# A change to a kernel

A Trainium2 kernel in Tile. Each change is traced through the code before it is run; then its result is given, and at the end why.

## The inputs

From the reference program:

~~~python
D_MODEL = 2048
BATCH = 1
SEQ = 256
DEPTH = 1
N_MEM = 256
LRU_WIDTH = D_MODEL
LRU_BLOCKS = 16
LRU_BLOCK_DIM = LRU_WIDTH // LRU_BLOCKS
CONV_WIDTH = 4
LRU_C = 8.0
HEAD_DIM = 128
N_Q_HEADS = 16
N_KV_HEADS = 4
Q_GROUP = N_Q_HEADS // N_KV_HEADS
WINDOW = 128
BLOCK = 128
N_X_HEADS = 4
X_HEAD_DIM = D_MODEL // N_X_HEADS
D_FF = 4 * D_MODEL
N_BRANCH = 3
ROPE_THETA = 10000.0
EPS = 1e-6
SPLITS = (LRU_WIDTH, LRU_WIDTH, N_Q_HEADS * HEAD_DIM, N_KV_HEADS * HEAD_DIM,
          N_KV_HEADS * HEAD_DIM, N_X_HEADS * X_HEAD_DIM, N_BRANCH * D_MODEL)
kernel_name = 'hybrid_rglru_swa_memxattn_block'
~~~

The reference program's inputs, by name, type and shape:

~~~text
x: float32 [1, 256, 2048]
mem: float32 [1, 256, 2048]
positions: int32 [1, 256]
norm_mix_pre: float32 [1, 2048]
norm_mix_post: float32 [1, 2048]
norm_mem: float32 [1, 2048]
w_in: float32 [1, 2048, 15360]
b_gate: float32 [1, 6144]
conv_w: float32 [1, 4, 2048]
conv_b: float32 [1, 2048]
wr_f: float32 [1, 16, 128, 128]
br_f: float32 [1, 16, 128]
wi_f: float32 [1, 16, 128, 128]
bi_f: float32 [1, 16, 128]
lam_f: float32 [1, 2048]
wr_b: float32 [1, 16, 128, 128]
br_b: float32 [1, 16, 128]
wi_b: float32 [1, 16, 128, 128]
bi_b: float32 [1, 16, 128]
lam_b: float32 [1, 2048]
attn_sink: float32 [1, 16]
w_mem_kv: float32 [1, 2048, 4096]
w_br_lru: float32 [1, 2048, 2048]
w_br_attn: float32 [1, 2048, 2048]
w_br_mem: float32 [1, 2048, 2048]
w_out: float32 [1, 2048, 2048]
norm_mlp_pre: float32 [1, 2048]
norm_mlp_post: float32 [1, 2048]
w_up: float32 [1, 2048, 8192]
w_down: float32 [1, 8192, 2048]
~~~

## The kernel

This version passes the check below. Parts that the changes do not touch are left out, as marked.

~~~python
from collections import deque
from contextlib import ExitStack
import concourse.bass as bass
import concourse.tile as tile
from concourse import mybir
from concourse.masks import make_identity
F32 = mybir.dt.float32
F32R = mybir.dt.float32r
BF16 = mybir.dt.bfloat16
I32 = mybir.dt.int32
AF = mybir.ActivationFunctionType
ALU = mybir.AluOpType
AX = mybir.AxisListType
P = 128
S = 256
D = 2048
KT = D // P
HALF = KT * P // 2
NFF = 4
NCH = 344
NPAGE = 29
EPS = 1e-6
MAGIC = 12582912.0
INV_2PI_NUM = 15915494309189533576888376337251436203445964574046
INV_2PI_DEN = 10 ** 50
TWO_PI = 6.2831850051879883
VEC = {}
def _vec_layout():
    at = 0
# ... lines 30 to 37 left out
NVEC = _vec_layout()
def _pieces(bits, count):
    from fractions import Fraction
    rest = Fraction(INV_2PI_NUM, INV_2PI_DEN)
    out = []
    for _ in range(count):
        e = 0
        while abs(rest) * Fraction(2) ** e < 1:
            e += 1
        scale = Fraction(2) ** (e + bits - 1)
        c = Fraction(round(rest * scale)) / scale
        out.append(float(c))
        rest -= c
    return out
class Body:
    def __init__(self, tc, ctx, io):
        self.tc, self.nc, self.io = tc, tc.nc, io
        ec = ctx.enter_context
        self.const = ec(tc.tile_pool(name="const", bufs=1))
        self.wraw = ec(tc.tile_pool(name="wraw", bufs=5))
        self.wsp = ec(tc.tile_pool(name="wsp", bufs=4))
        self.pages = ec(tc.tile_pool(name="pages", bufs=NPAGE))
        self.tmp = ec(tc.tile_pool(name="tmp", bufs=6))
        self.small = ec(tc.tile_pool(name="small", bufs=6))
        self.pmm = ec(tc.tile_pool(name="pmm", bufs=4, space=bass.MemoryType.PSUM))
        self.psc = ec(tc.tile_pool(name="psc", bufs=2, space=bass.MemoryType.PSUM))
        self.ptp = ec(tc.tile_pool(name="ptp", bufs=1, space=bass.MemoryType.PSUM))
        self.pav = ec(tc.tile_pool(name="pav", bufs=1, space=bass.MemoryType.PSUM))
        self.plan = []
        self.held = {}
        self.bg = deque()
    def page_fp(self, name):
        return self.pages.tile([P, 4, S], F32, tag="pg", name=name)
    def page_act(self, name):
        return self.pages.tile([P, 2, 2 * S], F32R, tag="pg", name=name)
    def act(self, name):
        return [None] * 8, name
    def t1(self, name="t1", bufs=None):
        return self.tmp.tile([P, S], F32, tag="t1", name=name)
    def pump(self, n=1):
        for _ in range(n):
            if self.bg:
                self.bg.popleft()()
    def flush(self):
        while self.bg:
            self.bg.popleft()()
    def part(self, src, hi, lo):
        nc = self.nc
        raw = self.wraw.tile([P, HALF], F32, tag="raw", name="raw")
        nc.sync.dma_start(raw, src)
        nc.scalar.activation(hi, raw, AF.Copy)
        nc.vector.tensor_tensor(lo, raw, hi.bitcast(F32), op=ALU.subtract)
    def emit(self, c, h):
        if c >= NCH or (c, h) in self.held:
            return
        wh = self.wsp.tile([P, HALF], F32R, tag="wh", name="wh")
        wl = self.wsp.tile([P, HALF], F32R, tag="wl", name="wl")
        self.part(self.io["wall"][c][:, h * HALF:(h + 1) * HALF], wh, wl)
        self.held[c, h] = (wh, wl)
    def ahead(self):
        for h in range(2):
            self.emit(len(self.plan), h)
    def chunk(self, spec):
        c = len(self.plan)
        self.plan.append(spec)
        for h in range(2):
            self.emit(c, h)
        return [self.held.pop((c, h)) for h in range(2)]
    def mm(self, ps, w, act, k):
        nc = self.nc
        wh, wl = (x[:, (k % 8) * P:(k % 8 + 1) * P] for x in w[k // 8])
# ... lines 109 to 115 left out
    def proj(self, act, spec):
        w = self.chunk(spec)
        ps = self.pmm.tile([P, 2 * S], F32, tag="mm", name="ps")
        for k in range(KT):
            self.mm(ps, w, act, k)
        self.ahead()
        return ps
    def quad(self, act, specs):
        nc = self.nc
        ps = [self.pmm.tile([P, 2 * S], F32, tag="mm", name="ps") for _ in range(4)]
# ... lines 126 to 141 left out
    def proj_one(self, act, spec):
        nc = self.nc
        w = self.chunk(spec)
        ps = self.pmm.tile([P, 2 * S], F32, tag="mm", name="ps")
        o = ps[:, :S]
        for k in range(KT):
# ... lines 148 to 150 left out
            nc.tensor.matmul(o, wh, a[:, S:], start=False, stop=False)
            nc.tensor.matmul(o, wl, a[:, :S], start=False, stop=(k == KT - 1))
        self.ahead()
        return o
    def proj_tok(self, act, specs, pump=2):
        nc = self.nc
        pst = [self.pmm.tile([P, 512], F32, tag="mm", name="pst") for _ in range(2)]
        for ci, spec in enumerate(specs):
            w = self.chunk(spec)
            for kk in range(4):
                k = ci * 4 + kk
                wh, wl = (x[:, (kk % 2) * 512:(kk % 2 + 1) * 512] for x in w[kk // 2])
                a = act[k // 2][:, k % 2, :]
                for t in range(2):
                    xh = a[:, t * P:(t + 1) * P]
                    xl = a[:, S + t * P:S + (t + 1) * P]
                    nc.tensor.matmul(pst[t], xh, wh, start=(k == 0), stop=False)
                    nc.tensor.matmul(pst[t], xh, wl, start=False, stop=False)
                    nc.tensor.matmul(pst[t], xl, wh, start=False, stop=(k == KT - 1))
            self.ahead()
            self.pump(pump)
        return pst
    def ysum(self, ps, out, r=None):
        t = self.t1("evac")
        self.nc.scalar.activation(t, ps[:, S:2 * S], AF.Copy)
        self.nc.vector.tensor_tensor(out, ps[:, :S], t, op=ALU.add)
        if r is not None:
            self.nc.gpsimd.tensor_tensor(out, out, r, op=ALU.mult)
    def split(self, src, hi, lo):
        self.nc.scalar.activation(hi, src, AF.Copy)
        self.nc.vector.tensor_tensor(lo, src, hi.bitcast(F32), op=ALU.subtract)
    def hl(self, act, t):
        a = act[t // 2]
        return a[:, t % 2, :S], a[:, t % 2, S:]
    def v(self, name, i):
        at = VEC[name] + i
        return self.vec[:, at:at + 1]
    def setup(self):
        nc, io = self.nc, self.io
        c = self.const
        self.vec = c.tile([P, NVEC], F32, name="vec")
        nc.sync.dma_start(self.vec, io["vec"])
        self.ones = c.tile([P, P], F32, name="ones")
        nc.gpsimd.memset(self.ones, 1.0)
        self.eps = c.tile([P, 1], F32, name="eps")
        nc.gpsimd.memset(self.eps, EPS)
        self.sink = c.tile([P, 16], F32, name="sink")
        self.nsink = c.tile([P, 16], F32, name="nsink")
        self.pos = c.tile([P, S], I32, name="pos")
        self.freq = c.tile([P, 1], F32, name="freq")
        self.cosr = c.tile([P, S], F32, name="cosr")
        self.sinr = c.tile([P, S], F32, name="sinr")
        self.rate = c.tile([P, 2, 32], F32, name="rate")
    def setup_rest(self):
# ... lines 205 to 210 left out
        self.ident = c.tile([P, P], F32, name="ident")
        make_identity(nc, self.ident)
        self.identb = c.tile([P, P], BF16, name="identb")
        make_identity(nc, self.identb)
        self.masks = []
        for t in range(2):
            m = c.tile([P, P], BF16, name=f"mask{t}")
# ... lines 218 to 224 left out
    def rates(self):
        nc = self.nc
        at = VEC["lam_f"]
        lam = self.vec[:, at:at + 32]
        def sm(name):
            return self.const.tile([P, 32], F32, name=name)
# ... lines 231 to 233 left out
        nc.scalar.activation(z, al, AF.Exp, scale=-1.0)
# ... lines 235 to 246 left out
    def rotary_tasks(self):
        nc = self.nc
        V = nc.vector
        box = {}
        def begin():
            pg = self.page_fp("rot4")
            box["v"] = [pg[:, i, :] for i in range(4)]
            ang, lo, n, acc = box["v"]
            hi = self.page_act("roth")[:, 0, :S]
            box["hi"] = hi.bitcast(F32)
            V.tensor_copy(ang, self.pos)
            V.tensor_scalar(ang, ang, self.freq[:, 0:1], None, op0=ALU.mult)
            V.tensor_copy(hi, ang)
            V.tensor_tensor(lo, ang, hi.bitcast(F32), op=ALU.subtract)
            V.memset(acc, 0.0)
        def whole(name, x):
            def go():
                _, lo, n, acc = box["v"]
                src = box["hi"] if name == "hi" else lo
                V.tensor_scalar(n, src, x, MAGIC, op0=ALU.mult, op1=ALU.add)
                V.tensor_scalar(n, n, -MAGIC, None, op0=ALU.add)
                V.scalar_tensor_tensor(n, src, x, n, op0=ALU.mult, op1=ALU.subtract)
                V.tensor_tensor(acc, acc, n, op=ALU.add)
            return go
        def direct(name, xs):
            def go():
                acc = box["v"][3]
                src = box["hi"] if name == "hi" else box["v"][1]
                for x in xs:
                    V.scalar_tensor_tensor(acc, src, x, acc, op0=ALU.mult, op1=ALU.add)
            return go
        def wave(out, shift):
            def go():
                _, lo, n, acc = box["v"]
                if shift:
                    V.tensor_scalar(acc, acc, shift, None, op0=ALU.add)
                V.tensor_scalar(n, acc, MAGIC, None, op0=ALU.add)
                V.tensor_scalar(n, n, -MAGIC, None, op0=ALU.add)
                V.tensor_tensor(acc, acc, n, op=ALU.subtract)
                nc.scalar.activation(out, acc, AF.Sin, scale=TWO_PI)
                nc.gpsimd.tensor_tensor(out, out, self.rx, op=ALU.mult)
                if not shift:
                    nc.gpsimd.tensor_scalar(out[:64], out[:64], -1.0, None, op0=ALU.mult)
            return go
        c = _pieces(12, 5)
        return ([begin] + [whole("hi", x) for x in c[:3]] + [whole("lo", x) for x in c[:2]]
                + [direct("hi", c[3:]), direct("lo", c[2:4]), wave(self.sinr, 0.0), wave(self.cosr, 0.25)])
    def rstd(self, ps_half, name, bufs=1):
        nc = self.nc
        r = self.tmp.tile([P, S], F32, tag=name, name=name, bufs=bufs)
        nc.scalar.activation(r, ps_half, AF.Sqrt, scale=1.0 / D, bias=self.eps[:, 0:1])
        nc.vector.reciprocal(r, r)
        return r
    def bsum(self, *accs):
        ps = self.psc.tile([P, 2 * S], F32, tag="sc", name="bs")
        for i, a in enumerate(accs):
            self.nc.tensor.matmul(ps[:, :S], self.ones, a, start=(i == 0), stop=(i == len(accs) - 1))
        return ps[:, :S]
    def pair_sq(self, eng, accs, key, y):
        if key not in accs:
            pg = self.page_fp("sq" + key)
            accs[key], accs[key, "t"] = pg[:, 0:2, :], pg[:, 2:4, :]
            eng.tensor_tensor(accs[key], y, y, op=ALU.mult)
        else:
            sq, t = accs[key], accs[key, "t"]
            eng.tensor_tensor(t, y, y, op=ALU.mult)
            eng.tensor_tensor(sq, sq, t, op=ALU.add)
    def square_into(self, acc, y, first):
        nc = self.nc
        if first:
            nc.gpsimd.tensor_tensor(acc, y, y, op=ALU.mult)
        else:
            t = self.t1("sqr")
            nc.gpsimd.tensor_tensor(t, y, y, op=ALU.mult)
            nc.gpsimd.tensor_tensor(acc, acc, t, op=ALU.add)
    def scaled_split(self, src, gcol, hi, lo):
        self.nc.scalar.activation(hi, src, AF.Identity, scale=gcol)
        self.nc.vector.scalar_tensor_tensor(lo, src, gcol, hi.bitcast(F32), op0=ALU.mult, op1=ALU.subtract)
    def by_token(self, r, name):
        nc = self.nc
        col = self.const.tile([P, 2], F32, name=name)
        for t in range(2):
            ps = self.psc.tile([P, 2 * S], F32, tag="sc", name="rt")
            nc.tensor.transpose(ps[:, :P], r[:, t * P:(t + 1) * P], self.ident)
            nc.vector.tensor_copy(col[:, t:t + 1], ps[:, 0:1])
        return col
    def first_act(self):
        nc = self.nc
        hm, accs = [], {}
        pages = [self.page_fp("xp") for _ in range(4)]
# ... lines 337 to 346 left out
        self.accs = accs
        return hm
    def pair_rstd(self, accs, name):
        return self.rstd(self.bsum(*(accs[k][:, i, :] for k in "pd" if k in accs for i in range(2))), name)
    def mem_tasks(self, mn):
        nc = self.nc
        accs, box = {}, {}
        def load(g):
            def go():
                box[g] = self.page_fp("mp")
                nc.sync.dma_start(box[g], self.io["memT"][:, 4 * g:4 * g + 4, :])
                for i in range(2):
                    self.pair_sq(nc.gpsimd, accs, "p", box[g][:, 2 * i:2 * i + 2, :])
            return go
        def norm(k):
            def go():
                if k % 2 == 0:
                    mn.append(self.page_act("mn"))
                self.scaled_split(box[k // 4][:, k % 4, :], self.v("norm_mem", k), *self.hl(mn, k))
            return go
        def stat():
            self.rm = self.pair_rstd(accs, "rm")
            self.rmcol = self.by_token(self.rm, "rmcol")
        out = []
        for g in range(4):
            out.append(load(g))
            out += [norm(4 * g + i) for i in range(4)]
        return out + [stat]
    def lru_group(self, g, hm, ylru, pump):
        nc = self.nc
        xrp = self.tmp.tile([P, 4, 260], F32, tag="xrp", name="xrp", bufs=1)
        nc.gpsimd.memset(xrp[:, :, 0:1], 0.0)
        nc.gpsimd.memset(xrp[:, :, S + 1:S + 3], 0.0)
        xc = self.page_fp("xc")
        xca = [self.page_act("xca") for _ in range(2)]
        gl = self.page_fp("gl")
        def conv(b):
            n = 4 * g + b
            o = xc[:, b, :]
            nc.vector.tensor_scalar(o, xrp[:, b, 0:S], self.v("conv_w", n), self.v("conv_b", n),
                                    op0=ALU.mult, op1=ALU.add)
            for j in range(1, 4):
                nc.vector.scalar_tensor_tensor(o, xrp[:, b, j:j + S], self.v("conv_w", 16 * j + n), o,
                                               op0=ALU.mult, op1=ALU.add)
            self.split(o, *self.hl(xca, b))
        if g == 0:
            pss = self.quad(hm, [("T", "w_in", 0, c) for c in range(4)])
            self.rx = self.pair_rstd(self.accs, "rx")
            self.startup()
            for b in range(4):
                self.ysum(pss[b], xrp[:, b, 1:S + 1], self.rx)
                conv(b)
        else:
            for b in range(4):
                ps = self.proj(hm, ("F", "w_in", (4 * g + b) * P))
                self.ysum(ps, xrp[:, b, 1:S + 1], self.rx)
                conv(b)
                self.pump(pump)
        for b in range(4):
            ps = self.proj(hm, ("F", "w_in", D + (4 * g + b) * P))
            self.ysum(ps, gl[:, b, :], self.rx)
            self.pump(pump)
        rp = [self.page_fp("rp") for _ in range(2)]
        ip = [self.page_fp("ip") for _ in range(2)]
        tt = nc.gpsimd.tensor_tensor
        box = {}
        def gate_weights(i):
            def go():
                pair = [self.pages.tile([P, HALF], F32R, tag="pg", name="gw") for _ in range(2)]
                self.part(self.io["wgate"][g][:, i * HALF:(i + 1) * HALF], *pair)
                box["w", i] = pair
            return go
        def gates(b, d):
            def go():
                n = 4 * g + b
                gh, gw = box["w", b // 2]
                xh, xl = self.hl(xca, b)
                ps = self.psc.tile([P, 2, S], F32, tag="sc", name="gps")
                for m in range(2):
                    at = (b % 2) * 512 + (2 * d + m) * P
                    wh, wl = gh[:, at:at + P], gw[:, at:at + P]
                    nc.tensor.matmul(ps[:, m, :], wh, xh, start=True, stop=False)
                    nc.tensor.matmul(ps[:, m, :], wh, xl, start=False, stop=False)
                    nc.tensor.matmul(ps[:, m, :], wl, xh, start=False, stop=True)
                sfx = "fb"[d]
                nc.scalar.activation(rp[d][:, b, :], ps[:, 0, :], AF.Sigmoid, bias=self.v("br_" + sfx, n))
                nc.scalar.activation(ip[d][:, b, :], ps[:, 1, :], AF.Sigmoid, bias=self.v("bi_" + sfx, n))
            return go
        def decay(d, b):
            def go():
                if b == 0:
                    box["T", d] = self.page_fp("T")
                    tt(ip[d], ip[d], xc, op=ALU.mult)
                T = box["T", d]
                at = 16 * d + 4 * g + b
                nc.scalar.activation(T[:, b, :], rp[d][:, b, :], AF.Tanh, scale=self.rate[:, 0, at:at + 1])
                nc.scalar.activation(rp[d][:, b, :], rp[d][:, b, :], AF.Exp, scale=self.rate[:, 1, at:at + 1])
            return go
        def beta(d):
            def go():
                a2 = self.page_fp("a2")
                tt(a2, rp[d], rp[d], op=ALU.mult)
                T = box["T", d]
                nc.vector.scalar_tensor_tensor(T, a2, 1.0, T, op0=ALU.add, op1=ALU.mult)
            return go
        def root(d):
            def go():
                T = box["T", d]
                nc.scalar.activation(T, T, AF.Sqrt)
                tt(ip[d], ip[d], T, op=ALU.mult)
            return go
        def gelu():
            nc.scalar.activation(gl, gl, AF.Gelu_apprx_tanh)
        def scan(d, b):
            def go():
                a, u, h = rp[d][:, b, :], ip[d][:, b, :], box["T", d][:, b, :]
                if d:
                    a, u, h = a[:, S - 1::-1], u[:, S - 1::-1], h[:, S - 1::-1]
                nc.vector.tensor_tensor_scan(h, a, u, 0.0, op0=ALU.mult, op1=ALU.add)
            return go
        def merge(b2):
            def go():
                s = slice(2 * b2, 2 * b2 + 2)
                tf, tb = box["T", 0], box["T", 1]
                tt(tf[:, s, :], tf[:, s, :], tb[:, s, :], op=ALU.add)
                nc.vector.tensor_tensor(gl[:, s, :], gl[:, s, :], tf[:, s, :], op=ALU.mult)
                pg = self.page_act("ylru")
                ylru.append(pg)
                self.split(gl[:, s, :], pg[:, :, :S], pg[:, :, S:])
            return go
        for i in range(2):
            self.bg.append(gate_weights(i))
            self.bg.extend(gates(b, d) for b in (2 * i, 2 * i + 1) for d in range(2))
        self.bg.extend(decay(d, b) for d in range(2) for b in range(4))
        self.bg.extend([beta(0), beta(1), root(0), root(1), gelu])
        for b in range(4):
            self.bg.extend([scan(0, b), scan(1, b)])
        self.bg.extend([merge(0), merge(1)])
    def rope(self, act, spec, hi, lo):
        nc = self.nc
        ps = self.proj(act, spec)
        y = self.t1("ry")
        self.ysum(ps, y)
        w = self.tmp.tile([P, S], F32, tag="swap", name="swap", bufs=3)
        nc.gpsimd.dma_start(w[:64], y[64:])
        nc.gpsimd.dma_start(w[64:], y[:64])
        nc.gpsimd.tensor_tensor(y, y, self.cosr, op=ALU.mult)
        nc.gpsimd.tensor_tensor(w, w, self.sinr, op=ALU.mult)
        nc.gpsimd.tensor_tensor(y, y, w, op=ALU.add)
        self.split(y, hi, lo)
    def softmax(self, ps, scale, head=None):
        nc = self.nc
        sm = self.small
        mx = sm.tile([P, 2], F32, tag="mx", name="mx")
        nc.vector.reduce_max(mx, ps, axis=AX.X)
        if head is None:
            nc.vector.tensor_scalar(mx, mx, -scale, None, op0=ALU.mult)
        else:
            nc.vector.tensor_scalar(mx, mx, -scale, self.nsink[:, head:head + 1], op0=ALU.mult, op1=ALU.min)
        pr = self.tmp.tile([P, 2, S], F32, tag="pr", name="pr", bufs=3)
        den = sm.tile([P, 2], F32, tag="den", name="den")
        for t in range(2):
            nc.scalar.activation(pr[:, t, :], ps[:, t, :], AF.Exp, bias=mx[:, t:t + 1], scale=scale,
                                 accum_out=den[:, t:t + 1])
        if head is not None:
            es = sm.tile([P, 2], F32, tag="es", name="es")
            nc.scalar.activation(es, mx, AF.Exp, bias=self.sink[:, head:head + 1], scale=1.0)
            nc.vector.tensor_tensor(den, den, es, op=ALU.add)
        nc.vector.reciprocal(den, den)
        for t in range(2):
            nc.vector.tensor_scalar(pr[:, t, :], pr[:, t, :], den[:, t:t + 1], None, op0=ALU.mult)
        return pr
    def p_transposed(self, pr):
        nc = self.nc
        tp = self.ptp.tile([P, 2, S], F32, tag="tp", name="tp")
        for kt in range(2):
            for t in range(2):
                nc.tensor.transpose(tp[:, kt, t * P:(t + 1) * P], pr[:, t, kt * P:(kt + 1) * P], self.ident)
        pt = self.page_act("pt")
        nc.scalar.activation(pt[:, :, :S], tp, AF.Copy)
        nc.vector.tensor_tensor(pt[:, :, S:], tp, pt[:, :, :S].bitcast(F32), op=ALU.subtract)
        return pt
    def attend(self, pt, vh, vl, at, hi, lo):
        nc = self.nc
        av = self.pav.tile([P, 2 * S], F32, tag="av", name="av")
        for kt in range(2):
            wh, wl = vh[:, kt, at:at + P], vl[:, kt, at:at + P]
            nc.tensor.matmul(av[:, :S], wh, pt[:, kt, :S], start=(kt == 0), stop=False)
            nc.tensor.matmul(av[:, :S], wh, pt[:, kt, S:], start=False, stop=False)
            nc.tensor.matmul(av[:, :S], wl, pt[:, kt, :S], start=False, stop=(kt == 1))
        nc.scalar.activation(hi, av[:, :S], AF.Copy)
        nc.vector.tensor_tensor(lo, av[:, :S], hi.bitcast(F32), op=ALU.subtract)
    def tok_split(self, pst, col, names):
        nc = self.nc
        vh = self.pages.tile([P, 2, 512], F32R, tag="pg", name=names[0])
        vl = self.pages.tile([P, 2, 512], F32R, tag="pg", name=names[1])
        for t in range(2):
            r = col[:, t:t + 1]
            nc.scalar.activation(vh[:, t, :], pst[t], AF.Identity, scale=r)
            nc.vector.scalar_tensor_tensor(vl[:, t, :], pst[t], r, vh[:, t, :].bitcast(F32),
                                           op0=ALU.mult, op1=ALU.subtract)
        return vh, vl
    def head_tasks(self, head, qa, ka, vh, vl, yattn):
        nc = self.nc
        kv = head // 4
        box = {}
        def scores():
            ps = self.psc.tile([P, 2, S], F32, tag="sc", name="sc")
            kh, kl = self.hl(ka, kv)
            for t in range(2):
                o = ps[:, t, :]
                far = ps[:, t, (1 - t) * P:(2 - t) * P]
                qh, ql = (x[:, t * P:(t + 1) * P] for x in qa)
                nc.tensor.matmul(o, qh, kh, start=True, stop=False)
                nc.tensor.matmul(far, self.identb, self.masks[t], start=False, stop=False)
                nc.tensor.matmul(o, qh, kl, start=False, stop=False)
                nc.tensor.matmul(o, ql, kh, start=False, stop=True)
            box["ps"] = ps
        def soft():
            box["pr"] = self.softmax(box["ps"], 128.0 ** -0.5, head)
        def trans():
            box["pt"] = self.p_transposed(box["pr"])
        def av():
            if yattn[head // 2] is None:
                yattn[head // 2] = self.page_act("yattn")
            self.attend(box["pt"], vh, vl, kv * P, *self.hl(yattn, head))
        return [scores, soft, trans, av]
    def mem_head(self, h, hm, mn, ymem):
        nc = self.nc
        qm = [self.page_act("qm") for _ in range(2)]
        for i in range(4):
            ps = self.proj(hm, ("F", "w_in", 7168 + (4 * h + i) * P))
            t = self.t1("y")
            self.ysum(ps, t, self.rx)
            self.split(t, *self.hl(qm, i))
            self.pump(2)
        mk = [self.page_act("mk") for _ in range(2)]
        for i in range(4):
            ps = self.proj(mn, ("F", "w_mem_kv", (4 * h + i) * P))
            t = self.t1("y")
            self.ysum(ps, t, self.rm)
            self.split(t, *self.hl(mk, i))
            self.pump(2)
        box = {}
        def scores():
            ps = self.psc.tile([P, 2, S], F32, tag="sc", name="msc")
            for t in range(2):
                o = ps[:, t, :]
                for i in range(4):
                    kh, kl = self.hl(mk, i)
                    qh, ql = self.hl(qm, i)
                    qh, ql = qh[:, t * P:(t + 1) * P], ql[:, t * P:(t + 1) * P]
                    nc.tensor.matmul(o, qh, kh, start=(i == 0), stop=False)
                    nc.tensor.matmul(o, qh, kl, start=False, stop=False)
                    nc.tensor.matmul(o, ql, kh, start=False, stop=(i == 3))
            box["ps"] = ps
        def soft():
            box["pr"] = self.softmax(box["ps"], 512.0 ** -0.5)
        def trans():
            box["pt"] = self.p_transposed(box["pr"])
        self.bg.extend([scores, soft, trans])
        pst = self.proj_tok(mn, [("T", "w_mem_kv", D + 512 * h, c) for c in range(4)])
        self.flush()
        mvh, mvl = self.tok_split(pst, self.rmcol, ("mvh", "mvl"))
        def av(i):
            def go():
                if i % 2 == 0:
                    ymem.append(self.page_act("ymem"))
                self.attend(box["pt"], mvh, mvl, i * P, *self.hl(ymem, 4 * h + i))
            return go
        self.bg.extend([av(i) for i in range(4)])
    def gate(self, j, n, hm):
        nc = self.nc
        ps = self.proj(hm, ("F", "w_in", 9216 + j * D + n * P))
        g = self.t1("gate")
        self.ysum(ps, g, self.rx)
        nc.scalar.activation(g, g, AF.Sigmoid, bias=self.v("b_gate", 16 * j + n))
        return g
    def branch(self, j, wname, n, y, g, out, prev):
        nc = self.nc
        ps = self.proj(y, ("F", wname, n * P))
        t = self.t1("br")
        self.ysum(ps, t)
        if prev is None:
            nc.gpsimd.tensor_tensor(out, t, g, op=ALU.mult)
        else:
            nc.gpsimd.tensor_tensor(t, t, g, op=ALU.mult)
            nc.gpsimd.tensor_tensor(out, t, prev, op=ALU.add)
    def startup(self):
        self.setup_rest()
        self.bg.append(self.rates)
        self.bg.extend(self.rotary_tasks())
    def run(self):
        nc = self.nc
        self.setup()
        hm = self.first_act()
        ylru, kact = [], []
        for g in range(4):
            self.lru_group(g, hm, ylru, 4)
            if 0 < g < 3:
                kact.append(self.page_act("kact"))
                for i in (2 * g - 2, 2 * g - 1):
                    self.rope(hm, ("F", "w_in", 6144 + i * P), *self.hl(kact, i))
                    self.pump(4)
            elif g == 3:
                self.rxcol = self.by_token(self.rx, "rxcol")
                pst = self.proj_tok(hm, [("T", "w_in", 6656, c) for c in range(4)], 4)
                vh, vl = self.tok_split(pst, self.rxcol, ("vh", "vl"))
        yattn = [None] * 8
        for i in range(8):
            qa = self.page_act("qa")
            pair = []
            for j in range(2):
                a = qa[:, j, :S], qa[:, j, S:]
                self.rope(hm, ("F", "w_in", 4096 + (2 * i + j) * P), *a)
                pair.append(self.head_tasks(2 * i + j, a, kact, vh, vl, yattn))
                self.pump(4)
            for a, b in zip(*pair):
                self.bg.extend([a, b])
        merged = []
        for n in range(KT):
            if n % 4 == 0:
                merged.append(self.page_fp("merged"))
            g = self.gate(0, n, hm)
            self.pump(4)
            self.branch(0, "w_br_lru", n, ylru, g, merged[n // 4][:, n % 4, :], None)
            self.pump(4)
        self.flush()
        mn = []
        self.bg.extend(self.mem_tasks(mn))
        for n in range(KT):
            g = self.gate(1, n, hm)
            self.pump(1)
            m = merged[n // 4][:, n % 4, :]
            self.branch(1, "w_br_attn", n, yattn, g, m, m)
            self.pump(1)
        self.flush()
        ymem = []
        for h in range(4):
            self.mem_head(h, hm, mn, ymem)
        self.flush()
        mg = []
        for n in range(KT):
            g = self.gate(2, n, hm)
            m = merged[n // 4][:, n % 4, :]
            self.branch(2, "w_br_mem", n, ymem, g, m, m)
            if n % 2 == 0:
                mg.append(self.page_act("mg"))
            self.split(m, *self.hl(mg, n))
        z, x1 = [], []
        acc = self.tmp.tile([P, S], F32, tag="sqacc", name="zacc", bufs=1)
        for n in range(KT):
# ... lines 699 to 710 left out
            else:
                ps = self.proj_one(mg, ("F", "w_out", n * P))
                last = self.t1("last")
                nc.scalar.activation(o, ps, AF.Copy)
                nc.vector.tensor_tensor(last, o, o, op=ALU.mult)
                nc.gpsimd.tensor_scalar(o, o, gcol, None, op0=ALU.mult)
        r = self.rstd(self.bsum(acc, last), "r1")
        accs = {}
        h2 = []
        for i in range(8):
# ... lines 721 to 729 left out
        for i in range(8):
            s = slice(2 * (i % 2), 2 * (i % 2) + 2)
            x = x1[i // 2][:, s, :]
            if i < 4:
                self.pair_sq(nc.gpsimd, accs, "p", x)
            else:
                self.pair_sq(nc.vector, accs, "d", x)
        r2 = self.pair_rstd(accs, "r2")
        z2 = []
        acc = self.tmp.tile([P, S], F32, tag="sqacc", name="oacc", bufs=1)
        for q in range(NFF):
# ... lines 741 to 752 left out
            for n in range(KT):
# ... lines 754 to 766 left out
                else:
                    ps = self.proj_one(u, ("D", q, n * P))
                    last = self.t1("last")
                    nc.vector.tensor_tensor(o, ps, o, op=ALU.add)
                    nc.vector.tensor_tensor(last, o, o, op=ALU.mult)
                    nc.gpsimd.tensor_scalar(o, o, gcol, None, op0=ALU.mult)
        r = self.rstd(self.bsum(acc, last), "r3")
        for i in (0, 5, 1, 6, 2, 7, 3, 4):
            s = slice(2 * (i % 2), 2 * (i % 2) + 2)
            eng = nc.gpsimd if i >= 5 else nc.vector
            o, x = z2[i // 2][:, s, :], x1[i // 2][:, s, :]
            for j in range(2):
# ... lines 779 to 786 left out
    def feature(m, cols):
        return m[:, cols].reshape(KT, P, P).transpose(1, 0, 2).reshape(P, KT * P)
# ... lines 789 to 800 left out
def kernel(**inputs):
# ... lines 802 to 806 left out
    def cols(m):
        return m.reshape(-1, P).T
    arrays = {
# ... lines 810 to 814 left out
        "freq": np.tile(np.float32(10000.0) ** (-np.arange(64, dtype=np.float32) / np.float32(64)), 2)
# ... lines 816 to 818 left out
    io = {
        n: nc.dram_tensor(n, v.shape, mybir.dt.from_np(v.dtype), kind="ExternalInput").ap()
# ... lines 821 to 824 left out
    io["wgate"] = nc.dram_tensor("wgate", (4, P, KT * P), F32, kind="ExternalInput").ap()
    io["wall"] = nc.dram_tensor("wall", (NCH, P, KT * P), F32, kind="ExternalInput").ap()
    io["out"] = nc.dram_tensor("out", (P, KT, S), F32, kind="ExternalOutput").ap()
# ... lines 828 to 835 left out
~~~

## The check

Each version is built for the chip and then run in the instruction-level simulator with its race detector on. The run must end, and the outputs must be finite and agree with the reference within bounds. A version can fail by a data race, a semaphore race, a deadlock, NaN or inf, wrong values, a read of memory that it has not written, or a refusal by the build. The simulator fills memory that was never written with NaN and refuses most reads of bytes that still belong to an earlier tile. Tile gives a tile its slot at its first write; tiles of one tag take their slots in the order in which the code first writes them, while other ready work may be reordered; a deadlock over slots is found when the kernel is built.

## Change 1, to the kernel above

~~~diff
--- before.py
+++ after.py
@@ -65,7 +65,7 @@
         self.pav = ec(tc.tile_pool(name="pav", bufs=1, space=bass.MemoryType.PSUM))
         self.plan = []
         self.held = {}
-        self.bg = deque()
+        self.streams = []
     def page_fp(self, name):
         return self.pages.tile([P, 4, S], F32, tag="pg", name=name)
     def page_act(self, name):
@@ -74,13 +74,16 @@
         return [None] * 8, name
     def t1(self, name="t1", bufs=None):
         return self.tmp.tile([P, S], F32, tag="t1", name=name)
-    def pump(self, n=1):
-        for _ in range(n):
-            if self.bg:
-                self.bg.popleft()()
-    def flush(self):
-        while self.bg:
-            self.bg.popleft()()
+    def later(self, *steps):
+        self.streams.append(deque(steps))
+    def tick(self):
+        for st in list(self.streams):
+            for fn in st.popleft():
+                fn()
+        self.streams = [st for st in self.streams if st]
+    def drain(self):
+        while self.streams:
+            self.tick()
     def part(self, src, hi, lo):
         nc = self.nc
         raw = self.wraw.tile([P, HALF], F32, tag="raw", name="raw")
@@ -152,7 +155,7 @@
             nc.tensor.matmul(o, wl, a[:, :S], start=False, stop=(k == KT - 1))
         self.ahead()
         return o
-    def proj_tok(self, act, specs, pump=2):
+    def proj_tok(self, act, specs):
         nc = self.nc
         pst = [self.pmm.tile([P, 512], F32, tag="mm", name="pst") for _ in range(2)]
         for ci, spec in enumerate(specs):
@@ -168,7 +171,7 @@
                     nc.tensor.matmul(pst[t], xh, wl, start=False, stop=False)
                     nc.tensor.matmul(pst[t], xl, wh, start=False, stop=(k == KT - 1))
             self.ahead()
-            self.pump(pump)
+            self.tick()
         return pst
     def ysum(self, ps, out, r=None):
         t = self.t1("evac")
@@ -289,8 +292,8 @@
                     nc.gpsimd.tensor_scalar(out[:64], out[:64], -1.0, None, op0=ALU.mult)
             return go
         c = _pieces(12, 5)
-        return ([begin] + [whole("hi", x) for x in c[:3]] + [whole("lo", x) for x in c[:2]]
-                + [direct("hi", c[3:]), direct("lo", c[2:4]), wave(self.sinr, 0.0), wave(self.cosr, 0.25)])
+        return [[begin]] + [[whole("hi", x)] for x in c[:3]] + [[whole("lo", x)] for x in c[:2]] + [
+            [direct("hi", c[3:]), direct("lo", c[2:4])], [wave(self.sinr, 0.0)], [wave(self.cosr, 0.25)]]
     def rstd(self, ps_half, name, bufs=1):
         nc = self.nc
         r = self.tmp.tile([P, S], F32, tag=name, name=name, bufs=bufs)
@@ -368,11 +371,12 @@
             self.rm = self.pair_rstd(accs, "rm")
             self.rmcol = self.by_token(self.rm, "rmcol")
         out = []
+        out.append([load(0)])
         for g in range(4):
-            out.append(load(g))
-            out += [norm(4 * g + i) for i in range(4)]
-        return out + [stat]
-    def lru_group(self, g, hm, ylru, pump):
+            out.append(([load(g + 1)] if g < 3 else []) + [norm(4 * g), norm(4 * g + 1)])
+            out.append([norm(4 * g + 2), norm(4 * g + 3)])
+        return out + [[stat]]
+    def lru_group(self, g, hm, ylru):
         nc = self.nc
         xrp = self.tmp.tile([P, 4, 260], F32, tag="xrp", name="xrp", bufs=1)
         nc.gpsimd.memset(xrp[:, :, 0:1], 0.0)
@@ -392,20 +396,20 @@
         if g == 0:
             pss = self.quad(hm, [("T", "w_in", 0, c) for c in range(4)])
             self.rx = self.pair_rstd(self.accs, "rx")
-            self.startup()
             for b in range(4):
                 self.ysum(pss[b], xrp[:, b, 1:S + 1], self.rx)
                 conv(b)
+            self.startup()
         else:
             for b in range(4):
                 ps = self.proj(hm, ("F", "w_in", (4 * g + b) * P))
                 self.ysum(ps, xrp[:, b, 1:S + 1], self.rx)
                 conv(b)
-                self.pump(pump)
+                self.tick()
         for b in range(4):
             ps = self.proj(hm, ("F", "w_in", D + (4 * g + b) * P))
             self.ysum(ps, gl[:, b, :], self.rx)
-            self.pump(pump)
+            self.tick()
         rp = [self.page_fp("rp") for _ in range(2)]
         ip = [self.page_fp("ip") for _ in range(2)]
         tt = nc.gpsimd.tensor_tensor
@@ -436,25 +440,27 @@
             def go():
                 if b == 0:
                     box["T", d] = self.page_fp("T")
-                    tt(ip[d], ip[d], xc, op=ALU.mult)
                 T = box["T", d]
                 at = 16 * d + 4 * g + b
                 nc.scalar.activation(T[:, b, :], rp[d][:, b, :], AF.Tanh, scale=self.rate[:, 0, at:at + 1])
                 nc.scalar.activation(rp[d][:, b, :], rp[d][:, b, :], AF.Exp, scale=self.rate[:, 1, at:at + 1])
             return go
+        def inject(d):
+            return lambda: tt(ip[d], ip[d], xc, op=ALU.mult)
+        def square(d):
+            def go():
+                box["a2", d] = self.page_fp("a2")
+                tt(box["a2", d], rp[d], rp[d], op=ALU.mult)
+            return go
         def beta(d):
             def go():
-                a2 = self.page_fp("a2")
-                tt(a2, rp[d], rp[d], op=ALU.mult)
                 T = box["T", d]
-                nc.vector.scalar_tensor_tensor(T, a2, 1.0, T, op0=ALU.add, op1=ALU.mult)
+                nc.vector.scalar_tensor_tensor(T, box["a2", d], 1.0, T, op0=ALU.add, op1=ALU.mult)
             return go
         def root(d):
-            def go():
-                T = box["T", d]
-                nc.scalar.activation(T, T, AF.Sqrt)
-                tt(ip[d], ip[d], T, op=ALU.mult)
-            return go
+            return lambda: nc.scalar.activation(box["T", d], box["T", d], AF.Sqrt)
+        def drive(d):
+            return lambda: tt(ip[d], ip[d], box["T", d], op=ALU.mult)
         def gelu():
             nc.scalar.activation(gl, gl, AF.Gelu_apprx_tanh)
         def scan(d, b):
@@ -464,39 +470,55 @@
                     a, u, h = a[:, S - 1::-1], u[:, S - 1::-1], h[:, S - 1::-1]
                 nc.vector.tensor_tensor_scan(h, a, u, 0.0, op0=ALU.mult, op1=ALU.add)
             return go
-        def merge(b2):
-            def go():
-                s = slice(2 * b2, 2 * b2 + 2)
-                tf, tb = box["T", 0], box["T", 1]
-                tt(tf[:, s, :], tf[:, s, :], tb[:, s, :], op=ALU.add)
-                nc.vector.tensor_tensor(gl[:, s, :], gl[:, s, :], tf[:, s, :], op=ALU.mult)
+        def both():
+            tt(box["T", 0], box["T", 0], box["T", 1], op=ALU.add)
+        def gated():
+            nc.vector.tensor_tensor(gl, gl, box["T", 0], op=ALU.mult)
+        def done(b2):
+            def go():
                 pg = self.page_act("ylru")
                 ylru.append(pg)
-                self.split(gl[:, s, :], pg[:, :, :S], pg[:, :, S:])
-            return go
-        for i in range(2):
-            self.bg.append(gate_weights(i))
-            self.bg.extend(gates(b, d) for b in (2 * i, 2 * i + 1) for d in range(2))
-        self.bg.extend(decay(d, b) for d in range(2) for b in range(4))
-        self.bg.extend([beta(0), beta(1), root(0), root(1), gelu])
-        for b in range(4):
-            self.bg.extend([scan(0, b), scan(1, b)])
-        self.bg.extend([merge(0), merge(1)])
+                self.split(gl[:, 2 * b2:2 * b2 + 2, :], pg[:, :, :S], pg[:, :, S:])
+            return go
+        self.later(
+            [gate_weights(0)],
+            [gates(0, 0), gates(0, 1)],
+            [gates(1, 0), gates(1, 1), gate_weights(1)],
+            [gates(2, 0), gates(2, 1)],
+            [gates(3, 0), gates(3, 1)],
+            [decay(0, 0), decay(0, 1), inject(0)],
+            [decay(0, 2), decay(0, 3), inject(1)],
+            [decay(1, 0), decay(1, 1), square(0)],
+            [decay(1, 2), decay(1, 3), beta(0)],
+            [square(1), gelu],
+            [beta(1), root(0)],
+            [root(1), drive(0)],
+            [drive(1), scan(0, 0), scan(0, 1)],
+            [scan(0, 2), scan(0, 3), scan(1, 0), scan(1, 1)],
+            [scan(1, 2), scan(1, 3)],
+            [both],
+            [gated],
+            [done(0)],
+            [done(1)],
+        )
     def rope(self, act, spec, hi, lo):
         nc = self.nc
         ps = self.proj(act, spec)
-        y = self.t1("ry")
+        y = self.tmp.tile([P, S], F32, tag="ry", name="ry", bufs=3)
         self.ysum(ps, y)
-        w = self.tmp.tile([P, S], F32, tag="swap", name="swap", bufs=3)
-        nc.gpsimd.dma_start(w[:64], y[64:])
-        nc.gpsimd.dma_start(w[64:], y[:64])
-        nc.gpsimd.tensor_tensor(y, y, self.cosr, op=ALU.mult)
-        nc.gpsimd.tensor_tensor(w, w, self.sinr, op=ALU.mult)
-        nc.gpsimd.tensor_tensor(y, y, w, op=ALU.add)
-        self.split(y, hi, lo)
-    def softmax(self, ps, scale, head=None):
+        w = self.tmp.tile([P, S], F32, tag="swap", name="swap", bufs=2)
+        def swap():
+            nc.sync.dma_start(w[:64], y[64:])
+            nc.sync.dma_start(w[64:], y[:64])
+        def turn():
+            nc.gpsimd.tensor_tensor(y, y, self.cosr, op=ALU.mult)
+            nc.gpsimd.tensor_tensor(w, w, self.sinr, op=ALU.mult)
+            nc.gpsimd.tensor_tensor(y, y, w, op=ALU.add)
+        return [[swap], [turn], [lambda: self.split(y, hi, lo)]]
+    def softmax(self, box, scale, head=None):
         nc = self.nc
         sm = self.small
+        ps = box["ps"]
         mx = sm.tile([P, 2], F32, tag="mx", name="mx")
         nc.vector.reduce_max(mx, ps, axis=AX.X)
         if head is None:
@@ -508,14 +530,19 @@
         for t in range(2):
             nc.scalar.activation(pr[:, t, :], ps[:, t, :], AF.Exp, bias=mx[:, t:t + 1], scale=scale,
                                  accum_out=den[:, t:t + 1])
+        es = None
         if head is not None:
             es = sm.tile([P, 2], F32, tag="es", name="es")
             nc.scalar.activation(es, mx, AF.Exp, bias=self.sink[:, head:head + 1], scale=1.0)
+        box["pr"], box["den"], box["es"] = pr, den, es
+    def normalized(self, box):
+        nc = self.nc
+        pr, den, es = box["pr"], box["den"], box["es"]
+        if es is not None:
             nc.vector.tensor_tensor(den, den, es, op=ALU.add)
         nc.vector.reciprocal(den, den)
         for t in range(2):
             nc.vector.tensor_scalar(pr[:, t, :], pr[:, t, :], den[:, t:t + 1], None, op0=ALU.mult)
-        return pr
     def p_transposed(self, pr):
         nc = self.nc
         tp = self.ptp.tile([P, 2, S], F32, tag="tp", name="tp")
@@ -563,30 +590,27 @@
                 nc.tensor.matmul(o, ql, kh, start=False, stop=True)
             box["ps"] = ps
         def soft():
-            box["pr"] = self.softmax(box["ps"], 128.0 ** -0.5, head)
+            self.softmax(box, 128.0 ** -0.5, head)
+        def norm():
+            self.normalized(box)
         def trans():
             box["pt"] = self.p_transposed(box["pr"])
         def av():
             if yattn[head // 2] is None:
                 yattn[head // 2] = self.page_act("yattn")
             self.attend(box["pt"], vh, vl, kv * P, *self.hl(yattn, head))
-        return [scores, soft, trans, av]
+        return [[scores], [soft], [norm], [trans], [av]]
     def mem_head(self, h, hm, mn, ymem):
         nc = self.nc
         qm = [self.page_act("qm") for _ in range(2)]
-        for i in range(4):
-            ps = self.proj(hm, ("F", "w_in", 7168 + (4 * h + i) * P))
-            t = self.t1("y")
-            self.ysum(ps, t, self.rx)
-            self.split(t, *self.hl(qm, i))
-            self.pump(2)
         mk = [self.page_act("mk") for _ in range(2)]
-        for i in range(4):
-            ps = self.proj(mn, ("F", "w_mem_kv", (4 * h + i) * P))
-            t = self.t1("y")
-            self.ysum(ps, t, self.rm)
-            self.split(t, *self.hl(mk, i))
-            self.pump(2)
+        for src, dst, wname, at, r in ((hm, qm, "w_in", 7168, self.rx), (mn, mk, "w_mem_kv", 0, self.rm)):
+            for i in range(4):
+                ps = self.proj(src, ("F", wname, at + (4 * h + i) * P))
+                t = self.tmp.tile([P, S], F32, tag="ry", name="my", bufs=3)
+                self.ysum(ps, t, r)
+                self.later([lambda t=t, dst=dst, i=i: self.split(t, *self.hl(dst, i))])
+                self.tick()
         box = {}
         def scores():
             ps = self.psc.tile([P, 2, S], F32, tag="sc", name="msc")
@@ -601,26 +625,26 @@
                     nc.tensor.matmul(o, ql, kh, start=False, stop=(i == 3))
             box["ps"] = ps
         def soft():
-            box["pr"] = self.softmax(box["ps"], 512.0 ** -0.5)
+            self.softmax(box, 512.0 ** -0.5)
+        def norm():
+            self.normalized(box)
         def trans():
             box["pt"] = self.p_transposed(box["pr"])
-        self.bg.extend([scores, soft, trans])
-        pst = self.proj_tok(mn, [("T", "w_mem_kv", D + 512 * h, c) for c in range(4)])
-        self.flush()
-        mvh, mvl = self.tok_split(pst, self.rmcol, ("mvh", "mvl"))
         def av(i):
             def go():
                 if i % 2 == 0:
                     ymem.append(self.page_act("ymem"))
-                self.attend(box["pt"], mvh, mvl, i * P, *self.hl(ymem, 4 * h + i))
-            return go
-        self.bg.extend([av(i) for i in range(4)])
-    def gate(self, j, n, hm):
+                self.attend(box["pt"], *box["v"], i * P, *self.hl(ymem, 4 * h + i))
+            return go
+        self.later([scores], [soft], [norm], [trans], *([av(i)] for i in range(4)))
+        pst = self.proj_tok(mn, [("T", "w_mem_kv", D + 512 * h, c) for c in range(4)])
+        box["v"] = self.tok_split(pst, self.rmcol, ("mvh", "mvl"))
+    def gate(self, j, n, hm, g):
         nc = self.nc
         ps = self.proj(hm, ("F", "w_in", 9216 + j * D + n * P))
-        g = self.t1("gate")
         self.ysum(ps, g, self.rx)
-        nc.scalar.activation(g, g, AF.Sigmoid, bias=self.v("b_gate", 16 * j + n))
+        self.later([lambda: nc.scalar.activation(g, g, AF.Sigmoid, bias=self.v("b_gate", 16 * j + n))])
+        self.tick()
         return g
     def branch(self, j, wname, n, y, g, out, prev):
         nc = self.nc
@@ -634,62 +658,65 @@
             nc.gpsimd.tensor_tensor(out, t, prev, op=ALU.add)
     def startup(self):
         self.setup_rest()
-        self.bg.append(self.rates)
-        self.bg.extend(self.rotary_tasks())
+        self.later([self.rates], *self.rotary_tasks())
     def run(self):
         nc = self.nc
         self.setup()
         hm = self.first_act()
         ylru, kact = [], []
         for g in range(4):
-            self.lru_group(g, hm, ylru, 4)
+            self.lru_group(g, hm, ylru)
             if 0 < g < 3:
                 kact.append(self.page_act("kact"))
                 for i in (2 * g - 2, 2 * g - 1):
-                    self.rope(hm, ("F", "w_in", 6144 + i * P), *self.hl(kact, i))
-                    self.pump(4)
+                    self.later(*self.rope(hm, ("F", "w_in", 6144 + i * P), *self.hl(kact, i)))
+                    self.tick()
             elif g == 3:
                 self.rxcol = self.by_token(self.rx, "rxcol")
-                pst = self.proj_tok(hm, [("T", "w_in", 6656, c) for c in range(4)], 4)
+                pst = self.proj_tok(hm, [("T", "w_in", 6656, c) for c in range(4)])
                 vh, vl = self.tok_split(pst, self.rxcol, ("vh", "vl"))
         yattn = [None] * 8
         for i in range(8):
             qa = self.page_act("qa")
-            pair = []
             for j in range(2):
                 a = qa[:, j, :S], qa[:, j, S:]
-                self.rope(hm, ("F", "w_in", 4096 + (2 * i + j) * P), *a)
-                pair.append(self.head_tasks(2 * i + j, a, kact, vh, vl, yattn))
-                self.pump(4)
-            for a, b in zip(*pair):
-                self.bg.extend([a, b])
+                steps = self.rope(hm, ("F", "w_in", 4096 + (2 * i + j) * P), *a)
+                self.later(*steps, *self.head_tasks(2 * i + j, a, kact, vh, vl, yattn))
+                self.tick()
         merged = []
         for n in range(KT):
             if n % 4 == 0:
                 merged.append(self.page_fp("merged"))
-            g = self.gate(0, n, hm)
-            self.pump(4)
+            g = self.gate(0, n, hm, self.t1("gate"))
             self.branch(0, "w_br_lru", n, ylru, g, merged[n // 4][:, n % 4, :], None)
-            self.pump(4)
-        self.flush()
+            self.tick()
+        self.drain()
         mn = []
-        self.bg.extend(self.mem_tasks(mn))
+        self.later(*self.mem_tasks(mn))
         for n in range(KT):
-            g = self.gate(1, n, hm)
-            self.pump(1)
+            g = self.gate(1, n, hm, self.t1("gate"))
             m = merged[n // 4][:, n % 4, :]
             self.branch(1, "w_br_attn", n, yattn, g, m, m)
-            self.pump(1)
-        self.flush()
+            self.tick()
+        self.drain()
         ymem = []
         for h in range(4):
             self.mem_head(h, hm, mn, ymem)
-        self.flush()
+        g2, g2p = [], [self.page_fp("g2") for _ in range(2)]
+        def next_gate():
+            n = len(g2)
+            if n < KT:
+                g2.append(g2p[n // 4 % 2][:, n % 4, :])
+                self.gate(2, n, hm, g2[n])
+        for _ in range(6):
+            next_gate()
+        self.drain()
         mg = []
         for n in range(KT):
-            g = self.gate(2, n, hm)
             m = merged[n // 4][:, n % 4, :]
-            self.branch(2, "w_br_mem", n, ymem, g, m, m)
+            self.branch(2, "w_br_mem", n, ymem, g2[n], m, m)
+            self.tick()
+            next_gate()
             if n % 2 == 0:
                 mg.append(self.page_act("mg"))
             self.split(m, *self.hl(mg, n))
~~~

### Trace

1. The diff, hunk by hunk.
- `bg`/`pump`/`flush` become `streams`/`later`/`tick`/`drain`: one step per live stream per tick.
- `proj_tok` ticks once per spec. `rotary_tasks` and `mem_tasks` return lists of steps.
- `lru_group`: `startup()` moves after the g=0 convs. `inject`, `square`, `drive`, `both`, `gated` and `done` split the old tasks into a 19-step stream (tag `pg`, 29 slots).
- `rope`: `y` moves from `t1` to tag `ry` (bufs=3), `swap` goes from 3 to 2, the swap DMAs go to `nc.sync`, and it returns steps.
- `softmax`/`normalized` pass through `box`.
- `mem_head`: `t` moves from `t1` (bufs=6) to `ry` (bufs=3), splits are deferred by `later`, and `box["v"]` is set late.
- `gate` takes `g` as an argument. In `run`, gate 2 gets two `g2` pages and runs six ahead.

2. Tick mechanics. `for fn in st.popleft()` never meets an empty deque, because `self.streams = [st for st in self.streams if st]` filters each tick. No step calls `later`, so the reassignment loses no stream.

3. Are `rate`, `cosr` and `sinr` written before use? The startup stream has 10 steps: rates, begin, five wholes, direct, two waves. It is queued before the four `gl` ticks of g=0, so it occupies ticks 1 to 10. Group 0's `decay` is its step 6, at tick 10, after `rates` at tick 1. The first `turn` is at tick 14, after the waves at 9 and 10. `ysum` and `conv` of g=0 need only `rx` and `vec`. This closes.

4. LRU arithmetic order. `inject(0)` at step 6 and `inject(1)` at step 7 follow all sigmoids (steps 2 to 5) and precede `drive` at steps 12 and 13. `square(0)` at step 8 follows the Exp of b=0..3 at steps 6 and 7; `square(1)` at step 10 follows steps 8 and 9. `root(0)` follows `beta(0)`; scans of d=0 follow `drive(0)`, and scans of d=1 at step 14 follow `drive(1)` at 13. Values are unchanged.

5. Heads. Steps are swap, turn, split, scores, soft, norm, trans, av. Head h starts at tick 37+h, and `kact`'s last split comes at tick 26. `vh`/`vl` are set before any av. Group 3 ends at tick 51, before the first `branch(0, ...)` reads `ylru`, whose eight entries are then appended. The swap DMAs into `w` and the later product are ordered by Tile's dependencies.

6. Pages in the LRU part, in code order. Group 2 starts at tick 23, group 3 at tick 33. Before tick 25: hm 8, ylru 2, kact 1, group 1 after step 12 has 7 (gl, rp 2, ip 2, T 2), group 2 after step 2 has 10, group 3's xc and first xca 2: 30 against 29. Is that a deadlock? The blocked write is group 3's xca. Group 2's `gates(1, d)` need no new page and no group 3 data; they free xca[0] and the first gate weights. Other ready work may be reordered, so it resolves. At tick 34 the count is 8+4+2+7+10=31, but group 2's scans need no page and free rp and ip. These overshoots drain.

7. Pages in `mem_tasks`. At `norm(14)`: hm 8, yattn 8, merged 4, mn 8, mp 1, sqp 1 = 30. `stat` reads only sqp and can run first. The old order had the same 30, so this overshoot is harmless in itself.

8. `mem_head`. `proj_tok` gives four ticks, which run scores, soft, norm and trans, so `box["v"]` is set before the first av. The avs of head h run one per tick during the first four projections of head h+1. Previously `pump(2)` ran them two per projection.

9. Pages in head 3, third tick. Streams run oldest first, so head 2's `av(2)` comes before the split of i=2. Already holding slots: hm 8, mn 8, merged 4, ymem[0..4] 5, head 2's pt 1, mvh and mvl 2, head 3's qm[0] 1. The sum is 29. `av(2)` does `ymem.append(self.page_act("ymem"))`, and `self.nc.scalar.activation(hi, av[:, :S], AF.Copy)` in `attend` first writes ymem[5]: a thirtieth. What can free a slot?

10. Candidates for a release.
- pt, mvh, mvl: last read by `av(3)`'s matmuls. They need the single `pav` slot, which `av(2)` holds until its evacuation into ymem[5].
- qm[0]: last read by head 3's scores, which need qm[1] and mk, both later first writes of the same tag.
- hm, merged, ymem: needed by the gate 2 and branch 2 loops.
- mn: last read by head 3's `proj_tok`. Only this remains, if those matmuls can run ahead.

11. The old code had the same 30 at its second `pump(2)`. There `t = self.t1("y")` had 6 slots shared with `evac`. With i=2, i=3, mk0, mk1 and mk2 holding five, mk3's evac takes the sixth and only mk3's `ps` stays in `pmm`. Three of four banks are left for the two `pst` tiles, so `proj_tok` runs ahead and frees mn. That is why the old count was survivable.

12. The new code at the same place: `t = self.tmp.tile([P, S], F32, tag="ry", name="my", bufs=3)`. The t of i=0 and i=1 have been split into qm[0] and released. The t of i=2, i=3 and mk0 wait on splits into qm[1] and mk[0], whose first writes come after ymem[5] in tag `pg`. All three `ry` slots are held.
- mk1, mk2, mk3: `ysum` makes its evac copy (three of six `t1`), but the add into `out` has no `ry` slot, so their three `ps` stay in `pmm`.
- `pmm` has bufs=4. `pst[0]` takes the fourth; `pst[1]` has none.
- Each mn page is read for `pst[0]` and `pst[1]` at every k, so no mn page is released. The weights of the first chunks are held too.

13. Can later work break it? Gate 2's `proj` also needs a `pmm` slot behind `pst[1]`, so hm stays. The `g2` pages come later in tag `pg`. Nothing else owns a page. The cycle is ymem[5] → page from mn → `pst[1]` → `pmm` from mk1 → `ry` from the t of i=2 → qm[1] → after ymem[5].

14. Remaining places. Gate 2: `next_gate` stays six ahead, and the `g2` slots for n+6 within eight columns are read by branch n first, so values hold. `proj` order only alters `plan`, which also drives packing; the count of chunks is the same. The new `sync` DMAs are SBUF to SBUF and legal. Tag `ry` adds 3 KiB and `swap` drops 1 KiB; the total cannot be formed because const tiles are left out.

15. Weighing. Values and ordering appear sound; the Trainium skill does not say how slots are arbitrated. The page cycle in head 3 depends only on counts (29 pages, 3 `ry`, 4 `pmm`, 1 `pav`) and holds on every schedule. The forecast is a slot deadlock reported when the kernel is built.

Verdict before the run: it deadlocks (chance of passing: 7 in 100).

### Result

The version deadlocked.

~~~text
DeadlockException: Deadlock detected!
Tile ymem_9879 (needed by I-9887, InstActivation from kernel.py::564) is waiting for a slot of tag 'pg' of pool 'pages' (bufs=29); all of that tag's slots are held by hm_103, hm_115, hm_127, hm_133, hm_139, hm_145, hm_151, hm_157, merged_4248, merged_4857, merged_5262, merged_5667, mn_6186, mn_6241, mn_6304, mn_6359, mn_6422, mn_6477, mn_6534, mn_6589, mvh_9696, mvl_9697, pt_9693, qm_9702, ymem_8450, ymem_8573, ymem_9103, ymem_9226, ymem_9756.
Tile av_9941 (needed by I-9942, InstMatmult from kernel.py::561) is waiting for a slot of tag 'av' (without tag= or offset=, a tile's tag is its name) of pool 'pav' (bufs=1); all of that tag's slots are held by av_9880.
Tile my_10049 (needed by I-10052, InstTensorTensor from kernel.py::179) is waiting for a slot of tag 'ry' of pool 'tmp' (bufs=3); all of that tag's slots are held by my_9874, my_9936, my_9997.
Tile pst_10161 (needed by I-10165, InstMatmult from kernel.py::170) is waiting for a slot of tag 'mm' of pool 'pmm' (bufs=4); all of that tag's slots are held by ps_10004, ps_10056, ps_10108, pst_10160.
Tile wh_10247 (needed by I-10251, InstActivation from kernel.py::91) is waiting for a slot of tag 'wh' (without tag= or offset=, a tile's tag is its name) of pool 'wsp' (bufs=4); all of that tag's slots are held by wh_10141, wh_10147, wh_10186, wh_10192.
Tile raw_10337 (needed by I-10338, InstDMACopy from kernel.py::90) is waiting for a slot of tag 'raw' (without tag= or offset=, a tile's tag is its name) of pool 'wraw' (bufs=5); all of that tag's slots are held by raw_10249, raw_10255, raw_10292, raw_10298, raw_10331.
If the tiles on a line above must be live at the same time, raise bufs= for their tag or give some of them another tag.
  line 855, in kernel: with tile.TileContext(nc) as tc, ExitStack() as ctx:
~~~

## Trying a fix

Steps 9 to 13 found this fault: ymem_9879 waits on 29 full pages, av_9941 behind av_9880, my_10049 behind my_9874, my_9936 and my_9997, and pst_10161 behind ps_10004, ps_10056, ps_10108 and pst_10160. The three-slot tag "ry" for mem_head's t set it off; t needs "t1".

~~~diff
--- before.py
+++ after.py
@@ -608,5 +608,5 @@
             for i in range(4):
                 ps = self.proj(src, ("F", wname, at + (4 * h + i) * P))
-                t = self.tmp.tile([P, S], F32, tag="ry", name="my", bufs=3)
+                t = self.t1("y")
                 self.ysum(ps, t, r)
                 self.later([lambda t=t, dst=dst, i=i: self.split(t, *self.hl(dst, i))])
~~~

In "t1", five t tiles and the last evac fill six slots, so only one ps stays in "mm" and both pst tiles fit. The last proj_tok then reads mn to its end and frees eight pages for ymem[5], qm[1] and mk. Later counts stay at or below 27 pages up to the last gate 2. The patch adds no space, but tag "ry" stays for rope, and the SBUF total rests on left-out tiles. A pass is likely. Chance of passing: 86 in 100.

The patched version passed the check.

The run confirms that mem_head's `t` in "t1" breaks the cycle; it also shows that the tiles fit, though it gives no SBUF total, and the patched version was not run on a chip. The patch cures the fault for the check. It keeps the late splits and gives up only the separate tag, shared with rope's `y`, for this `t`, which again competes with `evac`. `t needs "t1"` says too much: by count, a fourth "ry" slot or `NPAGE = 30` would also break the cycle, both untested.

## Why change 1 failed

The deciding rule, from the check's text, is that tiles of one tag are first written in the order of the code. A temporary whose split writes a page that comes after a blocked page in that order therefore keeps its slot. Before the change the same page count was survivable because `t` drew on six slots: enough projections could leave `pmm` for both `pst` tiles, and the matmuls that release mn ran ahead.

On a chip. The build stops while the instructions are being ordered, so no program exists and nothing reaches a chip.

The trace in hindsight. Steps 9, 12 and 13 decided it, and they hold.

Step 14 is false in "`g2` slots for n+6 within eight columns are read by branch n first": gate n+6 reuses the column of gate n-2, whose reader is branch n-2, earlier still, so the conclusion stands.

Step 14's remark on packing rests on left-out lines. Step 11's account of the old code was an inference from counts; the patched version, which puts `t` back in `t1` and passes with the splits still late, agrees with it.

The first result settles the doubts of steps 6 and 7: their overshoots drained, because ordering reached head 3. The patched version's pass settles the later places for the check.

To carry over. When a temporary moves to a tag with fewer slots and its consumer is deferred behind page allocations, follow whether full temporaries hold PSUM tiles that the page-releasing matmuls need.
